# A change to a kernel

A Trainium2 kernel in Tile. Each change is traced through the code before it is run; then its result is given, and at the end why.

## The inputs

From the reference program:

~~~python
D_MODEL = 1024
BATCH = 1
SEQ = 1024
DEPTH = 2
N_MIXERS = 2
N_DIFF = (DEPTH + 1) // 2
N_GLA = DEPTH // 2
DIFF_HEADS = 8
DIFF_HEAD_DIM = 64
DIFF_V_DIM = 2 * DIFF_HEAD_DIM
DIFF_WIDTH = DIFF_HEADS * 2 * DIFF_HEAD_DIM
ROPE_THETA = 10000.0
Q_BLOCK = 128
LAMBDA_INIT_STD = 0.1
GLA_HEADS = 4
GLA_KEY_DIM = D_MODEL // 2
GLA_VAL_DIM = D_MODEL
GLA_DK = GLA_KEY_DIM // GLA_HEADS
GLA_DV = GLA_VAL_DIM // GLA_HEADS
GLA_GATE_RANK = 16
GLA_GATE_TEMP = 16.0
GLA_CHUNK = 64
D_FF = 2816
CONV_WIDTH = 3
NORM_EPS = 1e-6
kernel_name = 'hybrid_diffattn_gla_convffn'
_drawn_inputs = setup_inputs
def setup_inputs(seed: int = 0) -> dict:
    key = jax.random.key(seed)
    ks = jax.random.split(key, 20)
    f32 = jnp.float32
    def w(k, shape, fan_in):
        return jax.random.normal(k, shape, f32) * (fan_in ** -0.5)
    def gain(k, shape):
        return 1.0 + 0.01 * jax.random.normal(k, shape, f32)
    return {
        'x': jax.random.normal(ks[0], (BATCH, SEQ, D_MODEL), f32),
        'norm_mix': gain(ks[1], (DEPTH, D_MODEL)),
        'norm_ffn': gain(ks[2], (DEPTH, D_MODEL)),
        'norm_final': gain(ks[3], (D_MODEL,)),
        'diff_w_qkv': w(ks[4], (N_DIFF, D_MODEL, 3 * DIFF_WIDTH), D_MODEL),
        'diff_w_o': w(ks[5], (N_DIFF, DIFF_WIDTH, D_MODEL), DIFF_WIDTH),
        'diff_lambda': LAMBDA_INIT_STD * jax.random.normal(ks[6], (N_DIFF, 4, DIFF_HEAD_DIM), f32),
        'diff_subln': gain(ks[7], (N_DIFF, DIFF_V_DIM)),
        'gla_w_in': w(ks[8], (N_GLA, D_MODEL, 2 * GLA_KEY_DIM + 2 * GLA_VAL_DIM), D_MODEL),
        'gla_w_a1': w(ks[9], (N_GLA, D_MODEL, GLA_GATE_RANK), D_MODEL),
        'gla_w_a2': w(ks[10], (N_GLA, GLA_GATE_RANK, GLA_KEY_DIM), GLA_GATE_RANK),
        'gla_b_a': 0.1 * jax.random.normal(ks[11], (N_GLA, GLA_KEY_DIM), f32),
        'gla_norm': gain(ks[12], (N_GLA, GLA_DV)),
        'gla_w_o': w(ks[13], (N_GLA, GLA_VAL_DIM, D_MODEL), GLA_VAL_DIM),
        'ffn_w_up': w(ks[14], (DEPTH, D_MODEL, 2 * D_FF), D_MODEL),
        'ffn_conv_w': w(ks[15], (DEPTH, CONV_WIDTH, 2 * D_FF), CONV_WIDTH),
        'ffn_conv_b': 0.01 * jax.random.normal(ks[16], (DEPTH, 2 * D_FF), f32),
        'ffn_w_down': w(ks[17], (DEPTH, D_FF, D_MODEL), D_FF),
    }
def setup_inputs(seed=0):
    import zlib
    import numpy as np
    out = dict(_drawn_inputs(seed))
    spreads = {}
    factors = {'norm_mix': 3.114,
     'norm_ffn': 5.679,
     'norm_final': 35.906,
     'diff_subln': 5.497,
     'gla_norm': 64.0,
     'ffn_conv_b': 5.743,
     'gla_b_a': 2.875}
    for name, (base, spread) in spreads.items():
        noise = np.random.default_rng([zlib.crc32(name.encode()), seed]).standard_normal(out[name].shape)
        drawn = base * np.exp(spread * noise) if base else spread * noise
        out[name] = __import__('jax').numpy.asarray(drawn.astype(out[name].dtype))
    for name, factor in factors.items():
        out[name] = (out[name] * factor).astype(out[name].dtype)
    return out
~~~

## The kernel

This version passes the check below.

~~~python
import math
from contextlib import ExitStack
import numpy as np
import concourse.bass as bass
import concourse.tile as tile
from concourse import mybir
from concourse._compat import with_exitstack
F32 = mybir.dt.float32
F32R = mybir.dt.float32r
I32 = mybir.dt.int32
AF = mybir.ActivationFunctionType
ALU = mybir.AluOpType
PSUM = bass.MemoryType.PSUM
DRAM = bass.MemoryType.DRAM
P = 128
D = 1024
T = 1024
NT = T // P
KT = D // P
EPS = 1e-6
HEADS = 8
ROPE_THETA = 10000.0
LAMBDA_INIT = 0.8 - 0.6 * math.exp(-0.3 * 0)
NEG = -1.0e30
GH = 4
DK = 128
DV = 256
CH = 128
NCH = T // CH
LEVELS = (64, 32, 16, 8, 4, 2, 1)
FF = 2816
NF = FF // P
GROUP = 2
LAST = 4
ON_POOL = ()
UNITS = (0, 1, 0, 1, 1, 1, 1, 1)
UNITS_FIRST = (0, 0, 1, 1, 1, 1, 1, 1)
@with_exitstack
def trunk(ctx, tc, x, norm_mix, norm_ffn, norm_final, wqk, wv, w_o, lam_in, subln,
          gqk, gv, gr, ga1, ga2, gba, gnorm, g_o, wup, conv, wdn,
          cos_t, sin_t, causal, lvl_mask, ident_in, out):
    nc = tc.nc
    const = ctx.enter_context(tc.tile_pool(name="const", bufs=1))
    wpool = ctx.enter_context(tc.tile_pool(name="wpool", bufs=2))
    small = ctx.enter_context(tc.tile_pool(name="small", bufs=4))
    slots = ctx.enter_context(tc.tile_pool(name="slots", bufs=1))
    psb = ctx.enter_context(tc.tile_pool(name="psb", bufs=2, space=PSUM))
    psm = ctx.enter_context(tc.tile_pool(name="psm", bufs=4, space=PSUM))
    dram = ctx.enter_context(tc.tile_pool(name="dram", bufs=1, space=DRAM))
    ident = const.tile([P, P], F32, name="ident")
    ones_f = const.tile([P, P], F32, name="ones_f")
    nc.vector.memset(ones_f, 1.0)
    ones = const.tile([P, P], F32R, name="ones")
    nc.vector.tensor_copy(ones, ones_f)
    mhalf = const.tile([P, 1], F32, name="mhalf")
    nc.vector.memset(mhalf, -0.5)
    XH = const.tile([P, NT, KT, P], F32R, name="XH")
    XL = const.tile([P, NT, KT, P], F32R, name="XL")
    o_scr = dram.tile([2 * HEADS, P, T], F32, name="o_scr")
    h_scr = dram.tile([NT, P, D], F32, name="h_scr")
    def f32(ap):
        return ap.bitcast(F32)
    def slot(i, name, dt=F32, shape=None):
        return slots.tile(shape or [P, 1024], dt, name=name, tag=f"s{i}")
    class Ring:
        def __init__(self, ids, dt=F32):
            self.ids, self.n, self.dt = ids, 0, dt
        def __call__(self, name, shape=None, dt=None):
            i = self.ids[self.n % len(self.ids)]
            self.n += 1
            return slot(i, name, dt or self.dt, shape)
    def mm_ps(name):
        return psm.tile([P, 512], F32, name=name, tag="mm")
    def big_ps(name):
        return psb.tile([P, 1024], F32, name=name, tag="big")
    last_load = []
    def staged(src):
        st = wpool.tile([P, 1024], F32, name="st", tag="st", bufs=3)
        last_load.append(nc.sync.dma_start(st, src))
        return st
    order, loaded = [], []
    def prefetch(eng_lo=None):
        while len(loaded) < 2 and order:
            s = order.pop(0)
            loaded.append((s, split_w(s, eng_lo)))
    def load_w(src, eng_lo=None):
        prefetch(eng_lo)
        s, w = loaded.pop(0)
        assert str(s) == str(src), (s, src)
        return w
    def split_w(src, eng_lo=None):
        st = staged(src)
        hi, lo = (wpool.tile([P, 1024], F32R, name="w" + z, tag="w" + z, bufs=2) for z in "hl")
        nc.scalar.copy(hi, st)
        (eng_lo or nc.gpsimd).tensor_tensor(lo, st, f32(hi), op=ALU.subtract)
        return hi, lo
    def load_split(src, ih, il, name, eng_lo=None):
        st = staged(src)
        h, lo = slot(ih, name + "h", F32R), slot(il, name + "l", F32R)
        nc.scalar.copy(h, st)
        (eng_lo or nc.gpsimd).tensor_tensor(lo, st, f32(h), op=ALU.subtract)
        return h, lo
    def mm3(ps, ah, al, bh, bl, first, last):
        nc.tensor.matmul(ps, lhsT=ah, rhs=bh, start=first, stop=False)
        nc.tensor.matmul(ps, lhsT=ah, rhs=bl, start=False, stop=False)
        nc.tensor.matmul(ps, lhsT=al, rhs=bh, start=False, stop=last)
    def project_T(ps, w, hf):
        wh, wl = (z.rearrange("p (k c) -> p k c", k=KT) for z in w)
        pv = ps.rearrange("p (a b) -> p a b", a=4)
        tt = slice(4 * hf, 4 * hf + 4)
        for k in range(KT):
            mm3(pv, wh[:, k, :], wl[:, k, :], XH[:, tt, k, :], XL[:, tt, k, :],
                k == 0, k == KT - 1)
    def project_tok(ps, w2, t):
        for k in range(KT):
            wh, wl = (z.rearrange("p (k c) -> p k c", k=4) for z in w2[k // 4])
            mm3(ps, XH[:, t, k, :], XL[:, t, k, :], wh[:, k % 4, :], wl[:, k % 4, :],
                k == 0, k == KT - 1)
    def half(hf):
        return slice(512 * hf, 512 * hf + 512)
    def load_gain(src):
        return staged(src.broadcast_to([P, D]))
    def norm_scale(src, hn, gain, eng=None):
        ss = small.tile([P, 1], F32, name="ss")
        nc.scalar.activation(hn, src, AF.Square, accum_out=ss)
        ms = small.tile([P, 1], F32, name="ms")
        nc.vector.tensor_scalar(ms, ss, 1.0 / D, EPS, op0=ALU.mult, op1=ALU.add)
        rs = small.tile([P, 1], F32, name="rs")
        nc.gpsimd.tensor_tensor(rs, ms, mhalf, op=ALU.pow)
        (eng or nc.vector).scalar_tensor_tensor(hn, src, rs, gain, op0=ALU.mult, op1=ALU.mult)
        return hn
    def norm_to_X(hn, t):
        for g in range(2):
            pt = mm_ps("pt")
            for j in range(4):
                k = 4 * g + j
                nc.tensor.transpose(pt[:, j * P:(j + 1) * P], hn[:, k * P:(k + 1) * P], ident)
            pv = pt.rearrange("p (a b) -> p a b", a=4)
            dst = (slice(None), t, slice(4 * g, 4 * g + 4), slice(None))
            nc.scalar.copy(XH[dst], pv)
            nc.vector.tensor_tensor(XL[dst], pv, f32(XH[dst]), op=ALU.subtract)
    waiting = []
    def flush():
        while waiting:
            norm_to_X(*waiting.pop(0))
    def split_rows(src, i):
        hl = slot(i, "hl", F32R, [P, 2, 512])
        nc.vector.tensor_copy(hl[:, 0, :], src)
        nc.vector.tensor_tensor(hl[:, 1, :], src, f32(hl[:, 0, :]), op=ALU.subtract)
        return hl
    def rstd_rows(hl, y, tmp, n):
        ss = mm_ps("ssp")
        nc.tensor.matmul(ss, lhsT=ones, rhs=hl[:, 0, :], start=True, stop=False)
        nc.tensor.matmul(ss, lhsT=ones, rhs=hl[:, 1, :], start=False, stop=True)
        nc.vector.tensor_scalar(tmp, ss, 1.0 / n, EPS, op0=ALU.mult, op1=ALU.add)
        nc.scalar.activation(y, tmp, AF.Ln)
        nc.scalar.activation(y, y, AF.Exp, scale=-0.5)
        nc.vector.scalar_tensor_tensor(tmp, tmp, -0.5, y, op0=ALU.mult, op1=ALU.mult)
        nc.vector.tensor_tensor(tmp, tmp, y, op=ALU.mult)
        nc.vector.scalar_tensor_tensor(y, tmp, 1.5, y, op0=ALU.add, op1=ALU.mult)
    def accumulate_tile(res, t, pairs, res_src=None):
        old = res[t]
        if old is None:
            old = res[t] = slot(RES[1][t], f"res{t}")
            nc.sync.dma_start(old, res_src(t))
        for dh in range(2):
            ps = mm_ps("pacc")
            for n, ((gh, gl), (wh, wl)) in enumerate(pairs):
                tok = slice(t * P, (t + 1) * P)
                mm3(ps, gh[:, tok], gl[:, tok], wh[:, half(dh)], wl[:, half(dh)],
                    n == 0, n == len(pairs) - 1)
            nc.vector.tensor_tensor(res[t][:, half(dh)], ps, old[:, half(dh)], op=ALU.add)
    RES = ((0, 1, 2, 3, 20, 21, 4, 5), (0, 1, 18, 3, 4, 5, 19, 20))
    HN = ([15, 22], [15, 16])
    G_SLOTS = ({0: (8, 9), 1: (10, 12), 2: (22, 25), 3: (11, 24), 4: (8, 9), 5: (10, 12), 6: (13, 26), 7: (6, 7)},
               {0: (8, 9), 1: (26, 10), 2: (2, 21), 3: (12, 13), 4: (8, 9), 5: (26, 10), 6: (24, 25), 7: (22, 23)})
    W_SLOTS = ({2: (14, 15), 3: (16, 17), 4: (18, 19), 5: (23, 14)},
               {2: (14, 15), 3: (16, 17), 4: (6, 7), 5: (11, 14)})
    class OutProjection:
        def __init__(self, layer, w_out, base, res_src):
            self.layer = layer
            self.hn, self.slots, self.w_slots = Ring(HN[layer]), G_SLOTS[layer], W_SLOTS[layer]
            self.w_out, self.base, self.res_src = w_out, base, res_src
            self.res, self.g, self.pairs = [None] * NT, {}, {}
        def put(self, k, cols, y):
            if k not in self.g:
                ih, il = self.slots[k]
                self.g[k] = slot(ih, "gh", F32R), slot(il, "gl", F32R)
            gh, gl = self.g[k]
            nc.scalar.copy(gh[:, cols], y)
            nc.vector.tensor_tensor(gl[:, cols], y, f32(gh[:, cols]), op=ALU.subtract)
        def prepare(self, ks):
            for k in ks:
                g = self.g.get(k) or load_split(o_scr[self.base + k], *self.slots[k], "g", nc.vector)
                w = load_split(self.w_out[k], *self.w_slots[k], "w", nc.vector if k % 2 else None) if k in self.w_slots else load_w(self.w_out[k])
                self.pairs[k] = g, w
        def first_units(self):
            def begin():
                with tc.issue_after(last_load[-1].ins):
                    for t in range(NT) if self.base == 0 else (0, 1, 3, 4, 5):
                        self.res[t] = slot(RES[self.layer][t], f"res{t}")
                        nc.sync.dma_start(self.res[t], self.res_src(t))
                self.prepare((0, 1))
            return ([begin]
                    + [lambda t=t: accumulate_tile(self.res, t, [self.pairs[0], self.pairs[1]], self.res_src)
                       for t in (range(NT) if self.base == 0 else (0, 1, 4, 5, 3, 2, 6, 7))])
        def rest(self, gain_src):
            self.prepare((2, 3))
            for t in range(NT):
                accumulate_tile(self.res, t, [self.pairs[2], self.pairs[3]])
            self.prepare((4, 6, 7, 5))
            gain = load_gain(gain_src)
            for t in range(NT):
                accumulate_tile(self.res, t, [self.pairs[k] for k in (4, 6, 7, 5)])
                flush()
                waiting.append((norm_scale(self.res[t], self.hn("hn"), gain), t))
    def ffn(layer, res, gain_src, after):
        cv = const.tile([P, 2 * NF, 4], F32, name="cv", tag="cv")
        nc.sync.dma_start(cv, conv[layer])
        u_ring = Ring(([25, 11, 24], [2, 6, 7])[layer])
        rest = [i for i in range(27) if i not in u_ring.ids and i not in RES[layer]]
        gh_ring, gl_ring, wd_ring = Ring(rest[:4], F32R), Ring(rest[4:8], F32R), Ring(rest[8:])
        def up_tile(f, u):
            w = load_w(wup[layer, f])
            ps = big_ps("ps_u")
            for hf in range(2):
                project_T(ps[:, half(hf)], w, hf)
                flush()
            nc.scalar.activation(u, ps, AF.Identity, bias=cv[:, f, 3:4], scale=cv[:, f, 2:3])
            nc.vector.scalar_tensor_tensor(u[:, 1:], ps[:, :T - 1], cv[:, f, 1:2], u[:, 1:],
                                           op0=ALU.mult, op1=ALU.add)
            nc.vector.scalar_tensor_tensor(u[:, 2:], ps[:, :T - 2], cv[:, f, 0:1], u[:, 2:],
                                           op0=ALU.mult, op1=ALU.add)
        def gated(f):
            a, b = u_ring("a"), u_ring("b")
            up_tile(f, a)
            up_tile(NF + f, b)
            nc.scalar.activation(a, a, AF.Silu)
            nc.vector.tensor_tensor(a, a, b, op=ALU.mult)
            gh, gl = gh_ring("gh"), gl_ring("gl")
            nc.scalar.copy(gh, a)
            nc.gpsimd.tensor_tensor(gl, a, f32(gh), op=ALU.subtract)
            w = load_split(wdn[layer, f], *(wd_ring.ids[(wd_ring.n + i) % 8] for i in range(2)), "wd")
            wd_ring.n += 2
            return (gh, gl), w
        ready, left = [], NF
        for f in range(NF):
            ready.append(gated(f))
            if len(ready) == GROUP + 1 and left > LAST:
                for t in range(NT):
                    accumulate_tile(res, t, ready[:GROUP])
                ready = ready[GROUP:]
                left -= GROUP
        gain = load_gain(gain_src)
        for t in range(NT):
            accumulate_tile(res, t, ready)
            flush()
            after(t, norm_scale(res[t], u_ring("hn"), gain))
    temps = Ring([8, 10])
    def rope_stack_units(h, st, parts=False):
        roped, vt = [temps("qr"), temps("kr")], temps("vt")
        sh = slot(12, "sh")
        QL = slot(9 + 2 * (h % 2), "ql", F32R)
        QH = [slot(4 * (h % 2) + m, f"qh{m}", F32R) for m in range(2)]
        KS = [slot(4 * (h % 2) + 2 + m, f"ks{m}", F32R) for m in range(2)]
        vh, vl = (slot(18 + i, "v" + "hl"[i], F32R) for i in range(2))
        st[h] = QH, QL, KS, vh, vl
        W = {}
        lo, up = slice(0, 64), slice(64, 128)
        def rope(s, hf):
            ps = mm_ps("psq")
            project_T(ps, W[s], hf)
            cols = half(hf)
            nc.vector.stream_shuffle(sh[:, cols], ps, [(i + 16) % 32 for i in range(32)])
            r = roped[s][:, cols]
            nc.vector.tensor_tensor(r, ps, st["cos"][:, cols], op=ALU.mult)
            nc.gpsimd.tensor_tensor(sh[:, cols], sh[:, cols], st["sin"][:, cols], op=ALU.mult)
            nc.gpsimd.tensor_tensor(r, r, sh[:, cols], op=ALU.add)
        def dma(dst, src):
            nc.sync.dma_start(f32(dst), f32(src))
        def stack_q():
            nc.scalar.copy(QH[0], roped[0])
            nc.gpsimd.tensor_tensor(QL, roped[0], f32(QH[0]), op=ALU.subtract)
            dma(QH[1][up], QH[0][up])
            dma(QH[1][lo], QH[0][up])
            dma(QH[0][up], QH[0][lo])
        def stack_k():
            kl = slot(12, "kl", F32R)
            nc.scalar.copy(KS[0], roped[1])
            nc.gpsimd.tensor_tensor(kl, roped[1], f32(KS[0]), op=ALU.subtract)
            dma(KS[1][up], KS[0][up])
            dma(KS[1][lo], kl[up])
            dma(KS[0][up], kl[lo])
        def value(hf):
            ps = mm_ps("psv")
            project_T(ps, W[2], hf)
            nc.scalar.copy(vt[:, half(hf)], ps)
        def value_T():
            for g in range(2):
                ps = mm_ps("psw")
                for j in range(4):
                    nc.tensor.transpose(ps[:, j * P:(j + 1) * P], vt[:, (4 * g + j) * P:(4 * g + j + 1) * P], ident)
                nc.scalar.copy(vh[:, half(g)], ps)
                nc.vector.tensor_tensor(vl[:, half(g)], ps, f32(vh[:, half(g)]), op=ALU.subtract)
        def load(s):
            W[s] = load_w((wqk[2 * h], wqk[2 * h + 1], wv[h])[s], nc.vector if h == 0 else None)
        if parts:
            return load, rope, stack_q, stack_k, value, value_T
        return [lambda: (load(0), rope(0, 0)), lambda: rope(0, 1),
                lambda: (load(1), rope(1, 0), stack_q()), lambda: rope(1, 1),
                lambda: (load(2), value(0), stack_k()), lambda: value(1), value_T]
    def attention_consts(st):
        nc.scalar.preload_act_table_set("natural_log_exp_and_others")
        for name, i, src in (("cos", 20, cos_t), ("sin", 21, sin_t), ("mask", 22, causal)):
            st[name] = slot(i, name)
            nc.sync.dma_start(st[name], src)
        sub = const.tile([P, 1], F32, name="sub")
        nc.sync.dma_start(sub, subln)
        nc.vector.tensor_scalar(sub, sub, 1.0 - LAMBDA_INIT, None, op0=ALU.mult)
        lv = slot(23, "lv")[:, :256].rearrange("p (a b) -> p a b", a=4)
        nc.sync.dma_start(lv, lam_in.broadcast_to([P, 256]).rearrange("p (a b) -> p a b", a=4))
        lp = slot(24, "lp")[:, :64]
        ls = const.tile([P, 2], F32, name="ls")
        lam = const.tile([P, 1], F32, name="lam")
        for i in range(2):
            nc.vector.tensor_tensor(lp, lv[:, 2 * i, :], lv[:, 2 * i + 1, :], op=ALU.mult)
            nc.vector.tensor_reduce(ls[:, i:i + 1], lp, axis=mybir.AxisListType.X, op=ALU.add)
        nc.scalar.activation(ls, ls, AF.Exp)
        nc.vector.tensor_tensor(lam, ls[:, 0:1], ls[:, 1:2], op=ALU.subtract)
        nc.vector.tensor_scalar(lam, lam, LAMBDA_INIT, None, op0=ALU.add)
        st["sub"], st["lam"] = sub, lam
    def attention(st, proj, value_T):
        p1_ring, p2_ring = Ring([23, 24]), Ring([25])
        a_ring = Ring([14, 15, 16, 17], F32R)
        def scores(h, i):
            w = (i + 1) * P
            QH, QL, KS, _, _ = st[h]
            qt = slice(i * P, (i + 1) * P)
            rc = small.tile([P, 2], F32, name="rc")
            sums = small.tile([P, 2], F32, name="sums")
            p = []
            for m in range(2):
                rows = slice(64 * m, 64 * m + 64)
                s_ps = big_ps("s_ps")
                for c in range(0, w, 512):
                    n = min(512, w - c)
                    nc.tensor.matmul(s_ps[:, c:c + n], lhsT=QH[m][:, qt], rhs=KS[m][:, c:c + n],
                                     start=True, stop=False)
                    nc.tensor.matmul(s_ps[:, c:c + n], lhsT=QL[rows, qt], rhs=KS[m][rows, c:c + n],
                                     start=False, stop=True)
                pm = (p1_ring, p2_ring)[m](f"p{m}")
                nmax = small.tile([P, 1], F32, name="nmax")
                nc.vector.tensor_tensor_reduce(
                    out=pm[:, :w], in0=s_ps[:, :w], in1=st["mask"][:, T - w:], scale=-0.125,
                    scalar=3.0e38, op0=ALU.add, op1=ALU.min, accum_out=nmax)
                nc.scalar.activation(pm[:, :w], pm[:, :w], AF.Exp, bias=nmax, scale=-1.0,
                                     accum_out=sums[:, m:m + 1])
                p.append(pm)
            nc.vector.reciprocal(rc, sums)
            p1, p2 = p
            nc.gpsimd.tensor_scalar(p2[:, :w], p2[:, :w], rc[:, 1:2], st["lam"], op0=ALU.mult, op1=ALU.mult)
            nc.vector.scalar_tensor_tensor(p1[:, :w], p1[:, :w], rc[:, 0:1], p2[:, :w],
                                           op0=ALU.mult, op1=ALU.subtract)
            return p1
        aT = {}
        def transposes(h, i, a):
            g, b = divmod(i, 2)
            if b == 0:
                aT[h, g] = [[a_ring("a" + z, [P, 4, 256]) for z in "hl"] for _ in range(g // 2 + 1)]
            for j0 in range(0, i + 1, 4):
                n = min(4, i + 1 - j0)
                pt = mm_ps("pta")
                for j in range(j0, j0 + n):
                    nc.tensor.transpose(pt[:, (j - j0) * P:(j - j0 + 1) * P], a[:, j * P:(j + 1) * P], ident)
                pv = pt.rearrange("p (a b) -> p a b", a=4)[:, :n, :]
                ah, al = (z[:, :n, b * P:(b + 1) * P] for z in aT[h, g][j0 // 4])
                nc.scalar.copy(ah, pv)
                nc.vector.tensor_tensor(al, pv, f32(ah), op=ALU.subtract)
        oT = {}
        def values(h, g):
            if g % 2 == 0:
                oT[h] = mm_ps("oT")
            o = oT[h][:, (g % 2) * 256:(g % 2) * 256 + 256]
            vh, vl = st[h][3:]
            nj = 2 * g + 2
            for j in range(nj):
                ah, al = aT[h, g][j // 4]
                q0 = P if j == nj - 1 else 0
                js = slice(j * P, (j + 1) * P)
                mm3(o[:, q0:], vh[:, js], vl[:, js], ah[:, j % 4, q0:], al[:, j % 4, q0:],
                    j == 0, j == nj - 1)
            if g % 2 == 1:
                finish(h, g // 2)
        def finish(h, hf):
            o = oT[h]
            a = slot(13, "sq", F32, [P, 2, 512])
            nc.scalar.activation(a[:, 0, :], o, AF.Square)
            on = slot(27, "on", F32, [P, 512])
            nc.scalar.mul(on, o, st["sub"])
            hl = split_rows(a[:, 0, :], 26)
            def rest():
                y = a[:, 1, :]
                rstd_rows(hl, y, a[:, 0, :], P)
                nc.vector.tensor_tensor(y, on, y, op=ALU.mult)
                if h == HEADS - 1:
                    proj.put(h, half(hf), y)
                else:
                    nc.sync.dma_start(o_scr[h, :, half(hf)], y)
            later.append(rest)
        pend, later = [], []
        def drain():
            while pend:
                h, i, a = pend.pop(0)
                transposes(h, i, a)
                if i % 2 == 1:
                    values(h, i // 2)
        for h in range(HEADS):
            units = rope_stack_units(h + 1, st) if h + 1 < HEADS else proj.first_units()
            next_v = units.pop() if h + 1 < HEADS else None
            for i in range(NT):
                a = scores(h, i)
                for _ in range((UNITS if h else UNITS_FIRST)[i] if h + 1 < HEADS else 1):
                    if units:
                        units.pop(0)()
                while later:
                    later.pop(0)()
                drain()
                if i == 0 and value_T is not None:
                    value_T()
                pend.append((h, i, a))
            if h + 1 == HEADS:
                drain()
            for u in units:
                u()
                while later:
                    later.pop(0)()
            value_T = next_v
    def gla(proj):
        masks = slot(23, "masks", I32, [P, len(LEVELS), P])
        st0 = wpool.tile([P, 1024], F32, name="st", tag="st", bufs=3).bitcast(I32)
        mv = st0[:, :len(LEVELS) * P].rearrange("p (a b) -> p a b", a=len(LEVELS))
        nc.sync.dma_start(mv, lvl_mask)
        nc.gpsimd.tensor_copy(masks, mv)
        gn = const.tile([P, 2], F32, name="gn")
        nc.sync.dma_start(gn, gnorm)
        ba = const.tile([P, GH], F32, name="ba")
        nc.sync.dma_start(ba, gba)
        a2s = wpool.tile([P, 1024], F32, name="st", tag="st", bufs=3)[:, :GH * DK]
        for i in range(P // 16):
            nc.sync.dma_start(a2s[16 * i:16 * i + 16], ga2)
        a2 = slot(25, "a2", F32R)[:, :GH * DK]
        nc.vector.tensor_copy(a2, a2s)
        nc.vector.tensor_tensor(a2[64:128], a2s[64:128], f32(a2[64:128]), op=ALU.subtract)
        z1 = slot(22, "z1", F32R)
        q, k, b, vs, sr, fac = {}, {}, {}, {}, {}, {}
        d_ring = Ring([8, 9, 10, 11])
        def gates():
            st = wpool.tile([P, 1024], F32, name="st", tag="st", bufs=3)
            a1f = st[:, :KT * 16].rearrange("p (k c) -> p k c", k=KT)
            nc.sync.dma_start(a1f, ga1)
            a1 = wpool.tile([P, 1024], F32R, name="wh", tag="wh", bufs=2).rearrange("p (k c) -> p k c", k=KT)
            av = a1.rearrange("p k (n z c) -> p k n z c", n=4, z=2)
            for n in range(4):
                nc.vector.tensor_copy(av[:, :, n, 0], a1f)
                nc.vector.tensor_tensor(av[:, :, n, 1], a1f, f32(av[:, :, n, 0]), op=ALU.subtract)
            for hf in range(2):
                ps = mm_ps("psz")
                pv = ps.rearrange("p (a b) -> p a b", a=4)
                tt = slice(4 * hf, 4 * hf + 4)
                for kk in range(KT):
                    nc.tensor.matmul(pv, lhsT=a1[:, kk, :], rhs=XH[:, tt, kk, :], start=kk == 0, stop=False)
                    nc.tensor.matmul(pv, lhsT=a1[:, kk, :], rhs=XL[:, tt, kk, :], start=False, stop=kk == KT - 1)
                z = z1[:, half(hf)]
                nc.scalar.copy(z, ps)
                for n in (32, 96):
                    nc.vector.tensor_tensor(z[n:n + 32], ps[n:n + 32], f32(z[n:n + 32]), op=ALU.subtract)
        def qk_units(hd):
            q[hd], k[hd] = slot(2 * (hd % 2), "q"), slot(2 * (hd % 2) + 1, "k")
            W = {}
            def unit(s, hf):
                if hf == 0:
                    W[s] = load_w(gqk[2 * hd + s])
                ps = mm_ps("psq")
                project_T(ps, W[s], hf)
                if s == 0:
                    nc.scalar.mul(q[hd][:, half(hf)], ps, DK ** -0.5)
                else:
                    nc.scalar.copy(k[hd][:, half(hf)], ps)
                flush()
            return [lambda s=s, hf=hf: unit(s, hf) for s in range(2) for hf in range(2)]
        def r_units(hd):
            sr[hd] = [slot(6 + e, "r") for e in range(2)]
            W = {}
            def unit(e, hf):
                if hf == 0:
                    W[e] = load_w(gr[2 * hd + e])
                ps = mm_ps("psr")
                project_T(ps, W[e], hf)
                last = nc.scalar.activation(sr[hd][e][:, half(hf)], ps, AF.Silu)
                if e == 1 and hf == 1:
                    with tc.issue_after(getattr(last, "ins", last)):
                        nc.scalar.preload_act_table_set("natural_log_exp_and_others")
            return [lambda e=e, hf=hf: unit(e, hf) for e in range(2) for hf in range(2)]
        def v_units(hd):
            vs[hd] = [[slot(14 + 2 * i + hf, "v" + "hl"[i], F32R, [P, 4, DV]) for hf in range(2)] for i in range(2)]
            W = []
            def unit(t):
                if t == 0:
                    W.extend(load_w(gv[2 * hd + i]) for i in range(2))
                ps = mm_ps("psv")
                project_tok(ps[:, :DV], W, t)
                vh, vl = (z[t // 4][:, t % 4, :] for z in vs[hd])
                nc.scalar.copy(vh, ps[:, :DV])
                nc.vector.tensor_tensor(vl, ps[:, :DV], f32(vh), op=ALU.subtract)
            return [lambda t=t: unit(t) for t in range(NT)]
        def decay(hd):
            b[hd] = slot(4 + hd % 2, "b")
            bb, e = b[hd], slot(12, "e")
            for hf in range(2):
                ps = mm_ps("psg")
                nc.tensor.matmul(ps, lhsT=a2[:, hd * DK:(hd + 1) * DK], rhs=z1[:, half(hf)], start=True, stop=True)
                nc.scalar.activation(e[:, half(hf)], ps, AF.Abs, bias=ba[:, hd:hd + 1])
                nc.vector.tensor_scalar(bb[:, half(hf)], ps, ba[:, hd:hd + 1], 0.0, op0=ALU.add, op1=ALU.min)
            nc.scalar.activation(e, e, AF.Exp, scale=-1.0)
            nc.scalar.activation(e, e, AF.Ln, bias=1.0)
            nc.gpsimd.tensor_tensor(e, bb, e, op=ALU.subtract)
            for c in range(0, T, CH):
                nc.vector.tensor_tensor_scan(bb[:, c:c + CH], ones_f, e[:, c:c + CH], 0.0,
                                             op0=ALU.mult, op1=ALU.add)
        def chunk(z, c):
            return z[:, c * P:(c + 1) * P]
        def level_units(hd):
            acc = slot(24, "acc")
            av = acc.rearrange("p (c i) -> p c i", c=NCH)
            qq, kk, bb = q[hd], k[hd], b[hd]
            def diagonal():
                ps = big_ps("psl")
                for c in range(NCH):
                    nc.tensor.matmul(chunk(ps, c), lhsT=chunk(kk, c), rhs=chunk(qq, c), start=True, stop=True)
                nc.vector.tensor_tensor(av, ps.rearrange("p (c i) -> p c i", c=NCH),
                                        ident[:, None, :].broadcast_to([P, NCH, P]), op=ALU.mult)
            def prepare(m):
                d = d_ring("d")
                def blocks(z):
                    return z.rearrange("p (n w) -> p n w", w=2 * m)
                bv, dv = blocks(bb), blocks(d)
                mid = bv[:, :, m - 1:m].broadcast_to([P, T // (2 * m), m])
                nc.vector.tensor_tensor(dv[:, :, :m], mid, bv[:, :, :m], op=ALU.subtract)
                nc.vector.tensor_tensor(dv[:, :, m:], bv[:, :, m:], mid, op=ALU.subtract)
                nc.scalar.activation(d, d, AF.Exp, scale=1.0 / 16)
                nc.gpsimd.tensor_tensor(dv[:, :, :m], dv[:, :, :m], blocks(kk)[:, :, :m], op=ALU.mult)
                nc.vector.tensor_tensor(dv[:, :, m:], dv[:, :, m:], blocks(qq)[:, :, m:], op=ALU.mult)
                return d
            def put(n, d):
                ps = big_ps("psl")
                pv, dv = (z.rearrange("p (c i) -> p c i", c=NCH) for z in (ps, d))
                ks, qs = slice(0, P - LEVELS[n]), slice(LEVELS[n], P)
                if n > 2:
                    ks = qs = slice(0, P)
                for c in range(NCH):
                    nc.tensor.matmul(pv[ks, c, qs], lhsT=dv[:, c, ks], rhs=dv[:, c, qs], start=True, stop=True)
                if n == 0:
                    nc.vector.tensor_copy(av[ks, :, qs], pv[ks, :, qs])
                else:
                    nc.vector.copy_predicated(av[ks, :, qs], masks[ks, n:n + 1, qs].broadcast_to([ks.stop, NCH, P - qs.start]),
                                              pv[ks, :, qs])
            return av, diagonal, prepare, put
        def across(hd):
            bv = b[hd].rearrange("p (c w) -> p c w", c=NCH)
            tot = bv[:, :, CH - 1:CH]
            fac[hd] = small.tile([P, NCH, 1], F32, name="fac", tag="fac", bufs=2)
            nc.scalar.activation(fac[hd], tot, AF.Exp, scale=1.0 / 16)
            kd, qd = d_ring("kd"), d_ring("qd")
            kv = kd.rearrange("p (c w) -> p c w", c=NCH)
            nc.vector.tensor_tensor(kv, tot.broadcast_to([P, NCH, CH]), bv, op=ALU.subtract)
            nc.scalar.activation(kd, kd, AF.Exp, scale=1.0 / 16)
            nc.scalar.activation(qd, b[hd], AF.Exp, scale=1.0 / 16)
            nc.gpsimd.tensor_tensor(k[hd], kd, k[hd], op=ALU.mult)
            nc.vector.tensor_tensor(q[hd], qd, q[hd], op=ALU.mult)
        def inside(hd, av):
            EH, EL = (slot(18 + i, "e" + "hl"[i], F32R, [P, 4, 2, P]) for i in range(2))
            O = slot(20, "odd", F32R, [P, 2, 4, P])
            for src, hi, lo in ((av[:, 0::2, :], EH[:, :, 0, :], EL[:, :, 0, :]),
                                (av[:, 1::2, :], O[:, 0], O[:, 1])):
                nc.scalar.copy(hi, src)
                nc.gpsimd.tensor_tensor(lo, src, f32(hi), op=ALU.subtract)
            return EH, EL, O
        def cross(hd, A):
            EH, EL, _ = A
            ps = mm_ps("psx")
            for B in range(4):
                nc.tensor.matmul(ps[:, B * P:(B + 1) * P], lhsT=chunk(k[hd], 2 * B), rhs=chunk(q[hd], 2 * B + 1),
                                 start=True, stop=True)
            pv = ps.rearrange("p (c i) -> p c i", c=4)
            nc.scalar.copy(EH[:, :, 1, :], pv)
            nc.vector.tensor_tensor(EL[:, :, 1, :], pv, f32(EH[:, :, 1, :]), op=ALU.subtract)
            for z, own, other in ((k[hd], 0, 1), (q[hd], 1, 0)):
                zv = z.rearrange("p (n c w) -> p n c w", n=4, c=2)[:, :, own, :]
                f = fac[hd].rearrange("p (n c) w -> p n c w", c=2)[:, :, other, :]
                nc.vector.tensor_tensor(zv, zv, f.broadcast_to([P, 4, P]), op=ALU.mult)
        def key_T(hd):
            kT = [d_ring("kt", None, F32R) for _ in range(2)]
            for c0, n in ((0, 4), (4, 2)):
                ps = mm_ps("psk")
                for c in range(n):
                    nc.tensor.transpose(chunk(ps, c), chunk(k[hd], c0 + c), ident)
                cols = slice(c0 * P, (c0 + n) * P)
                nc.scalar.copy(kT[0][:, cols], ps[:, :n * P])
                nc.vector.tensor_tensor(kT[1][:, cols], ps[:, :n * P], f32(kT[0][:, cols]), op=ALU.subtract)
            return kT
        def state(hd, B, kT, S):
            ps = mm_ps("pss")
            vh, vl = vs[hd]
            for i in range(2):
                c = 2 * B + i
                mm3(ps[:, :DV], chunk(kT[0], c), chunk(kT[1], c), vh[c // 4][:, c % 4, :], vl[c // 4][:, c % 4, :],
                    i == 0, i == 1)
            if B == 0:
                nc.vector.tensor_copy(S[:, 0, :], ps[:, :DV])
            else:
                f = small.tile([P, 1], F32, name="f")
                nc.vector.tensor_tensor(f, fac[hd][:, 2 * B, :], fac[hd][:, 2 * B + 1, :], op=ALU.mult)
                nc.vector.scalar_tensor_tensor(S[:, B, :], S[:, B - 1, :], f, ps[:, :DV], op0=ALU.mult, op1=ALU.add)
        def outputs(hd, hf, A, S):
            EH, EL, O = A
            vh, vl = vs[hd]
            o = big_ps("og")
            for e in range(2):
                es = slice(e * P, (e + 1) * P)
                for B in (2 * hf, 2 * hf + 1):
                    c = 512 * e + (B % 2) * 256
                    ov = o[:, c:c + 256]
                    v = [(z[B // 2][:, (2 * B) % 4, es], z[B // 2][:, (2 * B) % 4 + 1, es]) for z in (vh, vl)]
                    mm3(ov.rearrange("p (c i) -> p c i", c=2), v[0][0], v[1][0], EH[:, B], EL[:, B], True, False)
                    mm3(ov[:, P:], v[0][1], v[1][1], O[:, 0, B, :], O[:, 1, B, :], False, B == 0)
                    if B:
                        nc.tensor.matmul(ov, lhsT=S[:, B - 1, es], rhs=q[hd][:, B * 256:B * 256 + 256],
                                         start=False, stop=True)
            return o
        def finish(hd, hf, o):
            a = slot(11 if hd == GH - 1 and hf else 12, "sq", F32, [P, 2, 512])
            nc.scalar.activation(a, o.rearrange("p (e i) -> p e i", e=2), AF.Square)
            for e in range(2):
                r = sr[hd][e][:, half(hf)]
                nc.vector.scalar_tensor_tensor(r, o[:, half(e)], gn[:, e:e + 1], r, op0=ALU.mult, op1=ALU.mult)
            nc.gpsimd.tensor_tensor(a[:, 0, :], a[:, 0, :], a[:, 1, :], op=ALU.add)
            hl = split_rows(a[:, 0, :], 13)
            return lambda: normed(hd, hf, a, hl)
        def normed(hd, hf, a, hl):
            y = a[:, 1, :]
            rstd_rows(hl, y, a[:, 0, :], DV)
            for e in range(2):
                r = sr[hd][e][:, half(hf)]
                nc.vector.tensor_tensor(r, r, y, op=ALU.mult)
                if hd == GH - 1:
                    proj.put(2 * hd + e, half(hf), r)
                else:
                    nc.sync.dma_start(o_scr[HEADS + 2 * hd + e, :, half(hf)], r)
        def run(units, n=1):
            for _ in range(n):
                if units:
                    units.pop(0)()
        for u in qk_units(0):
            u()
        nc.scalar.preload_act_table_set("natural_log_exp_and_others")
        gates()
        decay(0)
        nxt = v_units(0)
        run(nxt, 2)
        for hd in range(GH):
            vu = nxt
            av, diagonal, prepare, put = level_units(hd)
            diagonal()
            ds = []
            for n, m in enumerate(LEVELS):
                ds.append(prepare(m))
                if n >= 1:
                    put(n - 1, ds[n - 1])
                run(vu)
            put(len(LEVELS) - 1, ds[-1])
            run(vu, NT)
            last = hd == GH - 1
            nxt = r_units(hd) + (proj.first_units() if last else qk_units(hd + 1))
            across(hd)
            A = inside(hd, av)
            run(nxt)
            cross(hd, A)
            run(nxt)
            kT = key_T(hd)
            S = slot(21, "S", F32, [P, 3, DV])
            for B in range(3):
                if B < 2:
                    run(nxt)
                state(hd, B, kT, S)
            if not last:
                decay(hd + 1)
            run(nxt, 2)
            rest = finish(hd, 0, outputs(hd, 0, A, S))
            run(nxt, 2)
            rest()
            rest = finish(hd, 1, outputs(hd, 1, A, S))
            run(nxt, 1)
            if not last:
                nxt = v_units(hd + 1)
                run(nxt, 2)
            else:
                run(nxt, 3)
            rest()
            if last:
                run(nxt, NT)
    for h in range(HEADS):
        order += [wqk[2 * h], wqk[2 * h + 1], wv[h]]
    for layer, w_out in enumerate((w_o, g_o)):
        order += [w_out[k] for k in (0, 1, 6, 7)] + [wup[layer, f + n] for f in range(NF) for n in (0, NF)]
        if layer == 0:
            order += [gqk[0], gqk[1]]
            for hd in range(GH):
                order += [gv[2 * hd], gv[2 * hd + 1]]
                order += [gr[2 * hd], gr[2 * hd + 1]]
                order += [gqk[2 * hd + 2], gqk[2 * hd + 3]] if hd + 1 < GH else []
    st = {}
    x_ring, h_ring = Ring([14, 15, 16, 17, 0, 1, 2, 3]), Ring([4, 5, 6, 7])
    xts = []
    for t in range(NT):
        xts.append(x_ring("xt"))
        nc.sync.dma_start(xts[t], x[t * P:(t + 1) * P, :])
        if t == 0:
            nc.sync.dma_start(ident, ident_in)
            gain = load_gain(norm_mix[0:1, :])
        if t == 3:
            prefetch(nc.vector)
    attention_consts(st)
    load, rope, stack_q, stack_k, value, value_T = rope_stack_units(0, st, True)
    for t in range(NT):
        norm_to_X(norm_scale(xts[t], h_ring("hn0"), gain, nc.gpsimd if t in ON_POOL else None), t)
        if t == 3:
            load(0)
            rope(0, 0)
        if t == 5:
            load(1)
            rope(1, 0)
    rope(0, 1)
    rope(1, 1)
    stack_q()
    load(2)
    value(0)
    stack_k()
    value(1)
    proj = OutProjection(0, w_o, 0, lambda t: x[t * P:(t + 1) * P, :])
    attention(st, proj, value_T)
    proj.rest(norm_ffn[0:1, :])
    def keep(t, hn):
        nc.sync.dma_start(h_scr[t], proj.res[t])
        waiting.append((hn, t))
    ffn(0, proj.res, norm_mix[1:2, :], keep)
    proj2 = OutProjection(1, g_o, HEADS, lambda t: h_scr[t])
    gla(proj2)
    proj2.rest(norm_ffn[1:2, :])
    ffn(1, proj2.res, norm_final, lambda t, hn: nc.sync.dma_start(out[t * P:(t + 1) * P, :], hn))
def _constants():
    f4 = np.float32
    pos = np.arange(64)
    quad, r = pos // 32, pos % 32
    freq = 16 * quad + r % 16
    inv = (1.0 / (ROPE_THETA ** (np.arange(0, 64, 2, dtype=np.float64) / 64))).astype(f4)
    ang = (np.arange(T, dtype=f4)[None, :] * inv[freq][:, None]).astype(np.float64)
    sign = np.where(r < 16, -1.0, 1.0)[:, None]
    cos = np.tile(np.cos(ang), (2, 1)).astype(f4)
    sin = np.tile(np.sin(ang) * sign, (2, 1)).astype(f4)
    causal = np.zeros((P, T), f4)
    causal[:, T - P:] = np.where(np.arange(P)[None, :] <= np.arange(P)[:, None], 0.0, NEG)
    j, i = np.arange(P)[:, None], np.arange(P)[None, :]
    masks = np.zeros((P, len(LEVELS), P), np.int32)
    for n, m in enumerate(LEVELS):
        masks[:, n, :] = (j // (2 * m) == i // (2 * m)) & (j % (2 * m) < m) & (i % (2 * m) >= m)
    return cos, sin, causal, masks, np.eye(P, dtype=f4)
def _stationary(w):
    n = w.shape[1] // P
    return np.ascontiguousarray(w.reshape(KT, P, n, P).transpose(2, 1, 0, 3)).reshape(n, P, KT * P)
def _moving(w):
    n = w.shape[1] // 256
    return np.ascontiguousarray(w.reshape(2, 4, P, n, 256).transpose(3, 0, 2, 1, 4)).reshape(2 * n, P, 1024)
def _rope_order():
    pos = np.arange(64)
    quad, r = pos // 32, pos % 32
    one = np.where(r < 16, 16 * quad + r, 32 + 16 * quad + r - 16)
    return np.concatenate([one, 64 + one])
def _layout(a):
    order = _rope_order()
    wq = a["diff_w_qkv"][0]
    qk = _stationary(wq[:, :2048]).reshape(2, HEADS, P, KT, P)[..., order]
    qk = np.ascontiguousarray(qk.transpose(1, 0, 2, 3, 4)).reshape(2 * HEADS, P, 1024)
    wi = a["gla_w_in"][0]
    gqk = _stationary(wi[:, :1024]).reshape(2, GH, P, 1024)
    gqk = np.ascontiguousarray(gqk.transpose(1, 0, 2, 3)).reshape(2 * GH, P, 1024)
    cw = np.concatenate([a["ffn_conv_w"], a["ffn_conv_b"][:, None, :]], axis=1)
    cw = cw.reshape(2, 4, 2 * NF, P).transpose(0, 3, 2, 1)
    cos, sin, causal, masks, eye = _constants()
    return {
        "x": a["x"][0], "norm_mix": a["norm_mix"], "norm_ffn": a["norm_ffn"],
        "norm_final": a["norm_final"][None, :],
        "wqk": qk, "wv": _stationary(wq[:, 2048:]),
        "w_o": a["diff_w_o"][0].reshape(HEADS, P, D),
        "lam": a["diff_lambda"].reshape(1, 256),
        "subln": a["diff_subln"].reshape(P, 1),
        "gqk": gqk, "gv": _moving(wi[:, 1024:2048]), "gr": _stationary(wi[:, 2048:]),
        "ga1": a["gla_w_a1"][0].reshape(KT, P, 16).transpose(1, 0, 2),
        "ga2": a["gla_w_a2"][0], "gba": a["gla_b_a"].reshape(GH, DK).T,
        "gnorm": a["gla_norm"].reshape(2, P).T,
        "g_o": a["gla_w_o"][0].reshape(HEADS, P, D),
        "wup": np.stack([_stationary(w) for w in a["ffn_w_up"]]),
        "conv": cw, "wdn": a["ffn_w_down"].reshape(2, NF, P, D),
        "cos": cos, "sin": sin, "causal": causal, "masks": masks, "eye": eye,
    }
def kernel(**inputs):
    import concourse.bacc as _bacc
    from concourse.bass_utils import run_bass_kernel_spmd as _run
    nc = _bacc.Bacc("TRN2", target_bir_lowering=False, num_devices=1)
    arrays, args = {}, []
    for name, a in _layout({k: np.asarray(v) for k, v in inputs.items()}).items():
        a = np.ascontiguousarray(a)
        arrays[f"in_{name}_dram"] = a
        args.append(nc.dram_tensor(f"in_{name}_dram", a.shape, mybir.dt.from_np(a.dtype), kind="ExternalInput").ap())
    args.append(nc.dram_tensor("out_0_dram", (T, D), F32, kind="ExternalOutput").ap())
    with tile.TileContext(nc, schedule_with_timeline_sim=True) as tc:
        trunk(tc, *args)
    r = _run(nc, [arrays], core_ids=[0])
    return r.results[0]["out_0_dram"].reshape(1, T, D)
~~~

## The check

Each version is built for the chip and then run in the instruction-level simulator with its race detector on. The run must end, and the outputs must be finite and agree with the reference within bounds. A version can fail by a data race, a semaphore race, a deadlock, NaN or inf, wrong values, a read of memory that it has not written, or a refusal by the build. The simulator fills memory that was never written with NaN and refuses most reads of bytes that still belong to an earlier tile. Tile gives a tile its slot at its first write; tiles of one tag take their slots in the order in which the code first writes them, while other ready work may be reordered; a deadlock over slots is found when the kernel is built. The race detector takes semaphore waits and drains, with what follows from them, as order. Queue order serves between TensorE's matmuls and transposes, except in the row-tile case below; on another engine it does not order a compute instruction's write after an earlier compute instruction's read, whatever the distance. It also counts as data races, when nothing orders them, two engines on one PSUM bank and 32-partition quadrant, reads included; two matmuls from different row tiles of one tiling mode into one bank and quadrant; and two Pool instructions in which different Q7 cores both read or both write the same 16 partitions, the cores being counted from each operand's start partition. A wait on an engine's compute instruction covers its earlier compute instructions. Most reads of SBUF or PSUM bytes last written under another tensor's name are refused, padding included.

## Change 1, to the kernel above

~~~diff
--- before.py
+++ after.py
@@ -140,8 +140,8 @@
             nc.scalar.copy(XH[dst], pv)
             nc.vector.tensor_tensor(XL[dst], pv, f32(XH[dst]), op=ALU.subtract)
     waiting = []
-    def flush():
-        while waiting:
+    def flush(lag=0):
+        while len(waiting) > lag:
             norm_to_X(*waiting.pop(0))
     def split_rows(src, i):
         hl = slot(i, "hl", F32R, [P, 2, 512])
@@ -171,7 +171,7 @@
                     n == 0, n == len(pairs) - 1)
             nc.vector.tensor_tensor(res[t][:, half(dh)], ps, old[:, half(dh)], op=ALU.add)
     RES = ((0, 1, 2, 3, 20, 21, 4, 5), (0, 1, 18, 3, 4, 5, 19, 20))
-    HN = ([15, 22], [15, 16])
+    HN = ([15, 22, 23], [15, 16])
     G_SLOTS = ({0: (8, 9), 1: (10, 12), 2: (22, 25), 3: (11, 24), 4: (8, 9), 5: (10, 12), 6: (13, 26), 7: (6, 7)},
                {0: (8, 9), 1: (26, 10), 2: (2, 21), 3: (12, 13), 4: (8, 9), 5: (26, 10), 6: (24, 25), 7: (22, 23)})
     W_SLOTS = ({2: (14, 15), 3: (16, 17), 4: (18, 19), 5: (23, 14)},
@@ -212,7 +212,7 @@
             gain = load_gain(gain_src)
             for t in range(NT):
                 accumulate_tile(self.res, t, [self.pairs[k] for k in (4, 6, 7, 5)])
-                flush()
+                flush(1)
                 waiting.append((norm_scale(self.res[t], self.hn("hn"), gain), t))
     def ffn(layer, res, gain_src, after):
         cv = const.tile([P, 2 * NF, 4], F32, name="cv", tag="cv")
@@ -254,7 +254,7 @@
         gain = load_gain(gain_src)
         for t in range(NT):
             accumulate_tile(res, t, ready)
-            flush()
+            flush(1)
             after(t, norm_scale(res[t], u_ring("hn"), gain))
     temps = Ring([8, 10])
     def rope_stack_units(h, st, parts=False):
@@ -342,8 +342,9 @@
             for m in range(2):
                 rows = slice(64 * m, 64 * m + 64)
                 s_ps = big_ps("s_ps")
-                for c in range(0, w, 512):
-                    n = min(512, w - c)
+                if w == 640:
+                    s_ps = s_ps[:, 256:]
+                for c, n in ((0, w),) if w <= 512 else ((0, 256), (256, 384)) if w == 640 else ((0, 512), (512, w - 512)):
                     nc.tensor.matmul(s_ps[:, c:c + n], lhsT=QH[m][:, qt], rhs=KS[m][:, c:c + n],
                                      start=True, stop=False)
                     nc.tensor.matmul(s_ps[:, c:c + n], lhsT=QL[rows, qt], rhs=KS[m][rows, c:c + n],
@@ -663,10 +664,10 @@
         for u in qk_units(0):
             u()
         nc.scalar.preload_act_table_set("natural_log_exp_and_others")
+        nxt = v_units(0)
         gates()
+        run(nxt, 2)
         decay(0)
-        nxt = v_units(0)
-        run(nxt, 2)
         for hd in range(GH):
             vu = nxt
             av, diagonal, prepare, put = level_units(hd)
~~~

### Trace

1. The hunks, in order.
- `flush(lag=0)`: pops `waiting` only while it is longer than `lag`.
- `HN[0]` gains slot 23 (tag `s23`); `HN[1]` stays `[15, 16]`.
- `rest`: `flush(1)` in the last accumulate loop; touches `hn` tiles, `mm` PSUM tiles, `XH`, `XL`.
- `ffn`: `flush(1)` in the last loop; `hn` comes from `u_ring`.
- `scores`: for `w == 640` the `big` tile is viewed from column 256 and cut as (0,256), (256,384).
- `gla`: `v_units(0)` moves before `gates()`, and two of its units move between `gates()` and `decay(0)`; touches `s14` to `s17`, `wh`, `wl`, `st`, `mm`.

2. The lagged flush in `rest`, by hand. Each trip runs `accumulate_tile`, `flush(1)`, then `norm_scale` writes a new `hn`.
- t=0: `waiting` empty, hn0 written, list [0].
- t=1: length 1, nothing popped, hn1 written, list [0,1].
- t=2: hn0 popped and transposed, hn2 written, list [1,2].
- t=7: hn5 popped, hn7 written, list [6,7].
When hn_t is written, hn_{t-1} is still unread and hn_{t-2} has had its transposes traced. Two slots are live at once.

3. Does layer 1, left at `[15, 16]`, have enough slots? hn0 takes `s15`, hn1 `s16`, hn2 `s15` again. The pool `slots` has `bufs=1`, so hn2 needs hn0 released. `flush(1)` at t=2 stands before `self.hn("hn")` and traces hn0's eight transposes, which need only hn0, `ident` and `mm` slots. At t=7, hn7 takes `s16` after hn5 was popped in the same trip. The earlier tenants of `s15` and `s16` are `W_SLOTS[1]` for k=2 and k=3, read only in the loop over `pairs[2], pairs[3]`, which ends earlier. No cycle forms in layer 1.

4. Who else holds `s23` in layer 0? `W_SLOTS[0]` has `5: (23, 14)`. `self.prepare((4, 6, 7, 5))` calls `load_split(self.w_out[5], 23, 14, "w", ...)`, since `5 in self.w_slots`. That makes `slot(23, "wh", F32R)`, written by `nc.scalar.copy(h, st)` before the loop starts. Its readers are in `accumulate_tile(self.res, t, [self.pairs[k] for k in (4, 6, 7, 5)])`: `mm3(ps, gh[:, tok], gl[:, tok], wh[:, half(dh)], ...)` reads it for every t from 0 to 7. The tile is released only after the matmuls of t=7.

5. The new ring in layer 0, `ids[n % 3]`: hn0 `s15`, hn1 `s22`, hn2 `s23`, hn3 `s15`, hn4 `s22`, hn5 `s23`, hn6 `s15`, hn7 `s22`. The first write of hn2, `nc.scalar.activation(hn, src, AF.Square, accum_out=ss)`, needs the single slot of `s23`, and so waits for the accumulate matmuls of t=7. Since other ready work may be reordered, the question is whether those matmuls can run without hn2.

6. The `mm` tag has `bufs=4`, and its tiles are first written in code order. From t=2 the order is: pacc2a, pacc2b, pt0a, pt0b; pacc3a, pacc3b, pt1a, pt1b; pacc4a, pacc4b, pt2a, pt2b; pacc5a onward. The first write of pt2a is `nc.tensor.transpose(pt[:, j * P:(j + 1) * P], hn[:, k * P:(k + 1) * P], ident)` on hn2, which reads what `scalar_tensor_tensor(hn, src, rs, gain, ...)` writes. pacc5a, pacc6a and pacc7a come after pt2a in tag order, so none can be first written before pt2a is. The chain closes: hn2 waits for `s23`; `s23` waits for the t=5, 6, 7 matmuls; these wait in `mm` order for pt2a; pt2a waits for hn2. The lag only moves pt2a from t=3 to t=4, still ahead of three trips that read `wh`. This is a cycle over slots on every schedule.

7. Why the old ring had no such cycle: `s15` is the low half of w2 and `s22` the high half of g2, both last read in the `pairs[2], pairs[3]` loop. Neither belongs to k in (4, 6, 7, 5), whose slots are 8, 9, 13, 26, 6, 7, 10, 12, 18, 19, 23, 14. Only the added 23 is in that list.

8. Leftovers from `rest` into `ffn`. hn6 and hn7 wait. `up_tile` runs `project_T(ps[:, half(hf)], w, hf)` then `flush()`. Half 0 reads `XH[:, 0:4]`, traced by then; `flush()` with lag 0 empties both before half 1 reads tiles 4 to 7. In layer 1, `s15` and `s16` reappear in the ffn rings only in `gated` after `up_tile` has flushed. The new norms reach `XH` before their readers.

9. The ffn tail. `u_ring` has three slots, 25, 11, 24 in layer 0; 44 earlier calls leave n%3 = 2, so hn0 takes `s24`, hn1 `s25`, hn2 `s11`, hn6 `s24`, hn7 `s25`. Three slots cover the lag. At `gla` start hn6 and hn7 wait. `a2 = slot(25, ...)` is written by `nc.vector.tensor_copy(a2, a2s)` before the `flush()` in the first `unit`, and needs hn7 released, as it did before the change. The transposes of hn6 and hn7 follow psq in `mm` order, and psq reads tiles 0 to 3 and `gqk[0]`. `masks` on `s23` is not held by `hn`. `acc` takes `s24` later. In layer 1 `after` never appends, so `flush(1)` is idle.

10. The `w == 640` split (i=4). The view starts at column 256 of 1024. Piece (0,256) is columns 256 to 511, bytes 1024 to 2047, bank 0 of the tile. Piece (256,384) is columns 512 to 895, bytes 2048 to 3583, bank 1. The Trainium skill, in "PSUM — Partial Sum Buffer", limits a matmul output to one bank and has the first matmul clear the bits of that bank only; each piece lies in one bank with its own `start=True`. The reader `s_ps[:, :w]` covers columns 256 to 895, all written. For w=768 the pieces are (0,512), (512,256), and for 1024 (0,512), (512,512), equal to the old loop.

11. The move in `gla`. `load_w` order is unchanged: `gates()` calls no `load_w`, and `gv[0]`, `gv[1]` still follow `gqk[1]`, so the assert holds. `a1` takes a `wh` slot while the prefetched `gv[0]` holds one; the second slot frees when `gqk[1]` is read, and `gv[1]` takes `a1`'s slot after the psz matmuls, which precede psv in `mm` order. `a2s` now holds one of three `st` slots until `a2` is written, which step 9 ties only to hn7's transposes. `decay(0)` reads `z1`, written by `gates()` earlier. No new cycle appears here.

12. Weighing. Steps 3, 8, 9, 10 and 11 close. Step 6 is certain: `hn` on `s23` in layer 0 needs the slot of the k=5 weight, whose later readers stand behind hn2's own transposes in `mm` order. A deadlock over slots is found at build time, before any simulated access, so the forecast is a deadlock reported while scheduling `proj.rest` of layer 0.

Verdict before the run: it deadlocks (chance of passing: 3 in 100).

### Result

The version deadlocked.

~~~text
DeadlockException: Deadlock detected!
Tile cv_14004 (needed by I-14005, InstDMACopy from kernel.py::219) is waiting for a slot of tag 'cv' (without tag= or offset=, a tile's tag is its name) of pool 'const' (bufs=1); all of that tag's slots are held by cv_5625.
Tile wh_5235 (needed by I-5237, InstTensorCopy from kernel.py::94) is waiting for a slot of tag 'wh' (without tag= or offset=, a tile's tag is its name) of pool 'wpool' (bufs=2); all of that tag's slots are held by wh_4520, wh_5229.
Tile st_5715 (needed by I-5716, InstDMACopy from kernel.py::79) is waiting for a slot of tag 'st' (without tag= or offset=, a tile's tag is its name) of pool 'wpool' (bufs=3); all of that tag's slots are held by st_5233, st_5251, st_5629.
Tile hn_5367 (needed by I-5369, InstActivation from kernel.py::125) is waiting for a slot of tag 's23' of pool 'slots' (bufs=1); all of that tag's slots are held by wh_5247.
If the tiles on a line above must be live at the same time, raise bufs= for their tag or give some of them another tag.
  line 826, in kernel: with tile.TileContext(nc, schedule_with_timeline_sim=True) as tc:
~~~

## Trying a fix

Steps 4 to 6 found this fault: `hn_5367`, needed by `I-5369`, waits for `s23`, held by `wh_5247`, the k=5 weight from `W_SLOTS[0]`. Layer 0 needs a third slot outside the last accumulation; 16 qualifies, since w3 is last read in the previous loop.

~~~diff
--- before.py
+++ after.py
@@ -172,5 +172,5 @@
             nc.vector.tensor_tensor(res[t][:, half(dh)], ps, old[:, half(dh)], op=ALU.add)
     RES = ((0, 1, 2, 3, 20, 21, 4, 5), (0, 1, 18, 3, 4, 5, 19, 20))
-    HN = ([15, 22, 23], [15, 16])
+    HN = ([15, 22, 16], [15, 16])
     G_SLOTS = ({0: (8, 9), 1: (10, 12), 2: (22, 25), 3: (11, 24), 4: (8, 9), 5: (10, 12), 6: (13, 26), 7: (6, 7)},
                {0: (8, 9), 1: (26, 10), 2: (2, 21), 3: (12, 13), 4: (8, 9), 5: (26, 10), 6: (24, 25), 7: (22, 23)})
~~~

In layer 0 hn2 and hn5 now take `s16`, whose w3 readers precede the last loop in `mm` order, so no slot waits for later trips. In `ffn` the first weight load reuses `s15` and `s16` only after `up_tile` has flushed hn6 and hn7. The slot count and space total stay as they were. The remaining risk is a fault hidden behind the deadlock, in the `gla` move or the 640-wide split; both traced clean. Chance of passing: 88 in 100.

The patched version passed the check.

The run confirms that the program with slot 16 builds and agrees with the reference in the simulator; it was not run on a chip, and no hunk was tested alone. The patch cures the fault, adds no order and gives up no part of the change. "Layer 0 needs a third slot" is false: step 2 counts two live tiles, and layer 1 passes with `[15, 16]`. By the code, leaving `HN[0]` at `[15, 22]` would also remove the cycle, since hn0 has been transposed when hn2 takes `s15`.

## Why change 1 failed

The rule that decides the case is that tiles of one tag are first written in the order in which the code writes them; the check's description states it. In the `mm` tag, a matmul of a later trip cannot overtake the first transpose into a tile that the code first writes earlier. The `cv`, `wh` and `st` lines are likely downstream of the cycle. Before the change, the layer 0 ring held only slots whose earlier tenants were last read before the last accumulation loop.

On a chip. The build stops while the instructions are being ordered, so no program exists and nothing reaches a chip.

The trace in hindsight. The forecast was right, and step 6 decided it on the slot clash found in steps 4 and 5. Steps 3, 8, 9, 10 and 11 expected no fault elsewhere, and the patched version, which keeps `flush(1)`, the `w == 640` split and the `gla` move, passes with all of them together. Step 11 omitted that `run(nxt, 2)` loads two weights, so `gr[0]` is also prefetched into `wh`; the pass shows no cycle there.

To carry over. When a slot number is added to a ring of one-slot tags, look it up in every slot table of that phase and list the last reader of its current tenant. If that reader stands later than the new tile's own consumer in the order of a tag whose tiles both are the first to write, the slots form a cycle.
